# A change to a kernel

A Trainium2 kernel in raw Bass. Each change is traced through the code before it is run; then its result is given, and at the end why.

## The inputs

From the reference program:

~~~python
D_MODEL = 1024
BATCH = 1
SEQ = 512
DEPTH = 2
CHUNK = 64
EPS = 1e-6
MASK_VALUE = -1e30
A_HEADS = 16
A_KV_HEADS = 2
A_GROUP = A_HEADS // A_KV_HEADS
A_HEAD_DIM = 64
A_WINDOW = 128
A_PREV_CHUNKS = A_WINDOW // CHUNK - 1
A_BAND = (A_PREV_CHUNKS + 1) * CHUNK
R_HEADS = 4
R_QK_DIM = 256
R_V_DIM = 256
R_ROPE_BASE = 10000.0
REL_BUCKETS = 32
REL_MAX_DIST = 128
N_GROUPS = 4
EXPERTS_PER_GROUP = 8
N_EXPERTS = N_GROUPS * EXPERTS_PER_GROUP
TOP_K = 2
D_EXPERT = 512
MOE_BLOCK = 128
IN_WIDTHS = (A_HEADS * A_HEAD_DIM, A_KV_HEADS * A_HEAD_DIM, A_KV_HEADS * A_HEAD_DIM,
             R_HEADS * R_QK_DIM, R_HEADS * R_QK_DIM, R_HEADS * R_V_DIM, R_HEADS * R_V_DIM,
             D_MODEL, D_MODEL)
IN_SPLITS = tuple(int(s) for s in np.cumsum(IN_WIDTHS)[:-1])
IN_TOTAL = int(sum(IN_WIDTHS))
kernel_name = "hybrid_swa_retention_hmoe_block"
_drawn_inputs = setup_inputs
def setup_inputs(seed: int = 0) -> dict:
    key = jax.random.key(seed)
    ks = jax.random.split(key, 18)
    def nrm(k, shape, scale):
        return jax.random.normal(k, shape, jnp.float32) * scale
    a_w = A_HEADS * A_HEAD_DIM
    r_w = R_HEADS * R_V_DIM
    return {
        "x": nrm(ks[0], (BATCH, SEQ, D_MODEL), 1.0),
        "rel_bias": nrm(ks[1], (REL_BUCKETS, A_HEADS), 0.5),
        "mix_norm": 1.0 + nrm(ks[2], (DEPTH, D_MODEL), 0.02),
        "w_in": nrm(ks[3], (DEPTH, D_MODEL, IN_TOTAL), D_MODEL ** -0.5),
        "q_norm": 1.0 + nrm(ks[4], (DEPTH, A_HEAD_DIM), 0.02),
        "k_norm": 1.0 + nrm(ks[5], (DEPTH, A_HEAD_DIM), 0.02),
        "sinks": nrm(ks[6], (DEPTH, A_HEADS), 0.5),
        "w_branch_a": nrm(ks[7], (DEPTH, a_w, D_MODEL), a_w ** -0.5),
        "w_branch_b": nrm(ks[8], (DEPTH, r_w, D_MODEL), r_w ** -0.5),
        "w_out": nrm(ks[9], (DEPTH, D_MODEL, D_MODEL), D_MODEL ** -0.5),
        "ffn_norm": 1.0 + nrm(ks[10], (DEPTH, D_MODEL), 0.02),
        "w_router_group": nrm(ks[11], (DEPTH, D_MODEL, N_GROUPS), D_MODEL ** -0.5),
        "w_router_expert": nrm(ks[12], (DEPTH, D_MODEL, N_EXPERTS), D_MODEL ** -0.5),
        "w_gate": nrm(ks[13], (DEPTH, N_EXPERTS, D_MODEL, D_EXPERT), D_MODEL ** -0.5),
        "w_up": nrm(ks[14], (DEPTH, N_EXPERTS, D_MODEL, D_EXPERT), D_MODEL ** -0.5),
        "w_down": nrm(ks[15], (DEPTH, N_EXPERTS, D_EXPERT, D_MODEL), D_EXPERT ** -0.5),
    }
def setup_inputs(seed=0):
    import zlib
    import numpy as np
    out = dict(_drawn_inputs(seed))
    spreads = {}
    factors = {'q_norm': 3.197, 'k_norm': 3.043, 'sinks': 37.024}
    for name, (base, spread) in spreads.items():
        noise = np.random.default_rng([zlib.crc32(name.encode()), seed]).standard_normal(out[name].shape)
        drawn = base * np.exp(spread * noise) if base else spread * noise
        out[name] = __import__('jax').numpy.asarray(drawn.astype(out[name].dtype))
    for name, factor in factors.items():
        out[name] = (out[name] * factor).astype(out[name].dtype)
    return out
~~~

## The kernel

This version passes the check below. Parts that the changes do not touch are left out, as marked.

~~~python
from contextlib import ExitStack
import numpy as np
import concourse.bass as bass
from concourse import mybir
# ... lines 5 to 10 stand in the diff
P = 128
D = 1024
T = 512
DEPTH = 2
KD = D // P
NT = T // P
CHUNK = 64
# ... lines 18 to 20 left out
BUCKETS = 32
NG, NE, F = 4, 32, 512
KF = F // P
BLK = 64
MAXBLK = NE + (2 * T - NE) // BLK + 1
# ... lines 26 to 28 left out
NREL = 192
# ... lines 30 to 37 left out
NCONST = _o
def shape_constants():
# ... lines 40 to 69 left out
    put("iota64", np.arange(BLK, dtype=np.float32)[None, :].repeat(P, 0))
    j = np.arange(NE)
    put("upper64", (j[:, None] < j[None, :]).astype(np.float32) * BLK)
    return c, onehot
# ... lines 74 to 80 stand in the diff
            plan += [(kind, 4 * g + i, chunk) for i in range(4)]
            chunk += 1
# ... lines 83 to 90 stand in the diff
        plan += [("wo", 4 + t, chunk + 1)]
        if t >= 1:
            plan += [("norm2", 2 * (t - 1), None), ("norm2", 2 * (t - 1) + 1, None)]
    plan += [("norm2", 2 * (NT - 1), None), ("norm2", 2 * (NT - 1) + 1, None)]
    chunk += 2
    return plan, chunk
PLAN, NCH = tile_plan()
NTILE = len(PLAN)
# ... lines 99 to 104 left out
for _g, _k in enumerate(("ga", "bra")):
    _s = [n for n, (k, _, _) in enumerate(PLAN) if k == _k][0]
    for _i in range(8):
# ... lines 108 to 116 stand in the diff
    order = {3: RQ, 4: RK, 5: RV, 6: RG, 7: GA, 8: GA + 512, 9: RQ + 512, 10: RK + 512, 11: RV + 512,
             12: RG + 512}
    cols.update(order)
    if i in cols:
        return "in", cols[i]
    return {13: ("bra", 0), 14: ("bra", 512), 15: ("in", GB), 16: ("brb", 0), 17: ("in", GB + 512),
            18: ("brb", 512), 19: ("out", 0), 20: ("out", 512)}[i]
def program(nc, x, rel_bias, mix_norm, w_in, q_norm, k_norm, sinks, w_branch_a, w_branch_b, w_out,
            ffn_norm, w_router_group, w_router_expert, w_gate, w_up, w_down, consts, onehot, out):
    ybuf = nc.dram_tensor("results_by_slot", (MAXBLK * BLK, D), F32, kind="Internal").ap()
# ... lines 127 to 134 stand in the diff
        hn = sb("hn", [P, NT, D])
        hT = sb("hT", [P, KD, T])
        ring = sb("ring", [P, 3, 4096])
        mix = sb("mix", [P, 3, 4096])
# ... lines 139 to 141 left out
        rg = sb("rg", [P, 4, T])
        ST = sb("ST", [P, 1280])
        kT = sb("kT", [P, KV, CHUNK + T])
        v0 = sb("v0", [P, NT, P])
        v1 = sb("v1", [P, NT, P])
        bias = sb("bias", [P, HEADS, BAND])
        cst = sb("cst", [P, NCONST])
        sq = sb("sq", [P, 2, T])
        rr = sb("rr", [P, T])
# ... lines 151 to 157 stand in the diff
        dest = sb("dest", [P, 2, NT], U32)
        bank = [ctx.enter_context(nc.psum_tensor(f"bank{i}", [P, 512], F32)) for i in range(8)]
        def C(name, rows=P):
            o, w = COFF[name]
            return cst[0:rows, o:o + w]
# ... lines 163 to 168 stand in the diff
        rv = rkv[:, 2048:4096].rearrange("p (k t) -> p k t", t=T)
# ... lines 170 to 175 stand in the diff
        act_s, act_g = hT[:, 3, 0:256], hT[:, 3, 256:512]
        act_T = hT[:, 4, 0:256].rearrange("q (j h r) -> q j h r", j=2, h=2)
        sel = PT[:, 0, :, :].rearrange("p a b -> p (a b)").rearrange("p (t s) -> p t s", t=NT)
# ... lines 179 to 198 left out
        w_arr = [sem(f"w_arr{i}") for i in range(6)]
        kv_arr = sem("kv_arr")
        setup_vec = sem("setup_vec")
        setup_pe = sem("setup_pe")
        rel_out = sem("rel_out")
# ... lines 204 to 209 stand in the diff
        ss_done = sem("ss_done")
        sd_done = sem("sd_done")
        hn_done = sem("hn_done")
        hT_a = sem("hT_a")
        hT_v = sem("hT_v")
# ... lines 215 to 219 left out
        v_done = sem("v_done")
# ... lines 221 to 238 left out
        ret_done = sem("ret_done")
        sga_done = sem("sga_done")
        sgb_done = sem("sgb_done")
        mg_done = sem("mg_done")
# ... lines 243 to 260 left out
        y_out = sem("y_out")
        y_in = [sem(f"y_in{p}") for p in range(2)]
        cmb = sem("cmb")
        link_v = sem("link_v")
        link_p = sem("link_p")
        out_st = sem("out_st")
        passed_pe, passed_pl, passed_sp, passed_dv = (sem(f"passed_{e}") for e in ("pe", "pl", "sp", "dv"))
        block = ctx.enter_context(nc.Block())
        @block.sync
        def _(sp):
            for t in range(NT):
                sp.dma_start(X[:, t, :], x[0, t * P:(t + 1) * P, :]).then_inc(x_in, 16)
# ... lines 273 to 275 left out
            def expert_weights(l, e, p, which):
                s = 3 * p + which
                src = (w_gate, w_up, w_down)[which]
                dst = (slot8, slot8, slot4)[which][s]
                src = src[bass.ds(l, 1), bass.ds(e, 1)].rearrange("a b (k q) n -> q (a b k) n", q=P)
                sp.dma_start(dst, src).then_inc(w_arr[s], 16)
            with sp.Fori(0, DEPTH) as l:
                sp.dma_start(gains[:, 0, :], mix_norm[bass.ds(l, 1), :].to_broadcast([P, D])).then_inc(gain_in, 16)
                for h in range(2):
                    sp.dma_start(qg[h * HD:(h + 1) * HD, :], q_norm[bass.ds(l, 1), :].rearrange("a d -> d a"))\
                        .then_inc(gain_in, 16)
                    sp.dma_start(kg[h * HD:(h + 1) * HD, :], k_norm[bass.ds(l, 1), :].rearrange("a d -> d a"))\
                        .then_inc(gain_in, 16)
# ... lines 289 to 297 stand in the diff
                                         w_in[bass.ds(l, 1), :, col:col + HD].rearrange(
                                             "a (k q) n -> q (a k) n", q=P)).then_inc(kv_arr, 16)
                        sp.dma_start(slot8[s][:, :, 256:384],
                                     w_in[bass.ds(l, 1), :, AV:AV + P].rearrange(
                                         "a (k q) n -> q (a k) n", q=P)).then_inc(kv_arr, 16)
                        continue
# ... lines 304 to 316 stand in the diff
                    for p in range(2):
                        n = sp.value_load(nblk[0:1, bass.ds(i * 2 + p, 1)], min_val=1, max_val=8)
                        sp.reg_add(cnt, cnt, n)
                        c = sp.snap(cnt)
                        sp.wait_ge(u_full, c + 1)
                        expert_weights(l, i * 2 + (p + 2), p, 0)
                        expert_weights(l, i * 2 + (p + 2), p, 1)
                        sp.wait_ge(y_full, c + 1)
                        expert_weights(l, i * 2 + (p + 2), p, 2)
# ... lines 326 to 345 stand in the diff
            pl.reg_mov(cnt, 0)
            glob = pl.alloc_register("pl_row")
            with pl.Fori(0, DEPTH) as l:
                def W(s, per, c):
                    pl.wait_ge(s, l * per + c)
                pairs = 0
                n_raw = 0
                for n, (kind, i, _) in enumerate(PLAN):
                    if kind in ("rq", "rk"):
                        n_raw += 1
                    if kind in ("rq", "rk") and i % 2 == 1:
# ... lines 357 to 362 stand in the diff
                        W(link_p, 48, 6 * pairs + 2)
                        pl.tensor_tensor(a, a, C("cos"), ALU.mult).then_inc(link_p, 1)
                        pl.tensor_tensor(b, b, C("cos"), ALU.mult).then_inc(link_p, 1)
                        W(link_p, 48, 6 * pairs + 4)
                        pl.tensor_tensor(a, a, rot[:, 0, :], ALU.subtract).then_inc(link_p, 1)
                        pl.tensor_tensor(b, b, rot[:, 1, :], ALU.add).then_inc(link_p, 1)
                        W(link_p, 48, 6 * pairs + 6)
                        pairs += 1
                        pl.sem_inc(rot_done, 1)
                    u = n - FIRST_R
                    if 0 <= u < UNITS:
                        W(dn_done, UNITS, u + 1)
                        pl.sem_inc(passed_pl, 1)
                        for hh in range(2):
# ... lines 377 to 383 stand in the diff
                    "a (k q) n -> q (a k) n", q=P)).then_inc(gain2_in, 16)
                pl.dma_start(gains[:, 1, :], ffn_norm[bass.ds(l, 1), :].to_broadcast([P, D])).then_inc(gain2_in, 16)
                pl.wait_ge(zero_out, 16 * (MAXBLK * BLK // P - 1))
                W(routed, 1, 1)
                pl.sem_inc(passed_pl, 1)
                pl.reg_mov(glob, 0)
                with pl.Fori(0, NE) as e:
                    nb = pl.value_load(nblk[0:1, bass.ds(e, 1)], min_val=1, max_val=8)
                    with pl.Fori(0, nb):
# ... lines 393 to 395 left out
                        pl.dma_start(ybuf[bass.ds(g * BLK, BLK), :].rearrange("r (h c) -> h r c", h=2), yrow)\
                            .then_inc(y_out, 16)
# ... lines 398 to 400 left out
                pl.wait_ge(y_out, c * 16 + 16)
                pl.sem_inc(passed_pl, 1)
                for t in range(NT):
                    if t >= 2:
                        W(cmb, 2 * NT, 2 * (t - 2) + 2)
                        pl.sem_inc(passed_pl, 1)
                    for k in range(2):
                        pl.indirect_dma_start(gathered[:, 4 * (t % 2) + 2 * k:4 * (t % 2) + 2 * k + 2, :]
# ... lines 409 to 415 stand in the diff
                pe.sem_inc(credit, 1)
            pe.wait_ge(const_in, 16 * 3)
# ... lines 418 to 423 left out
            with pe.Fori(0, DEPTH) as l:
                def W(s, per, c):
                    pe.wait_ge(s, l * per + c)
# ... lines 427 to 438 left out
                def logits(u):
# ... lines 440 to 444 left out
                    pe.sem_inc(passed_pe, 1)
# ... lines 446 to 477 left out
                def scores(h, part):
                    hl = h % 2
# ... lines 480 to 493 left out
                def ret_out(h, e):
                    hl = h % 2
# ... lines 496 to 516 left out
                for n, (kind, i, ch) in enumerate(PLAN):
                    b = n % NB_PJ
                    ps = bank[b]
                    W(free[b], BANK_USES[b], bank_n[b] + 1)
                    bank_n[b] += 1
                    if kind in ("norm", "norm2"):
                        t, half = i // 2, i % 2
                        W(hn_done, 2 * NT, NT * (kind == "norm2") + t + 1)
                        for k in range(4):
                            ins = pe.transpose(ps[:, k * P:(k + 1) * P], hn[:, t, (4 * half + k) * P:
# ... lines 527 to 578 stand in the diff
                        if m >= 1:
                            W(sq_r, 10, m)
                            head_mean(1, [(C("blk64"), sq[:, (m - 1) % 2, :])])
# ... lines 582 to 587 left out
                    if 1 <= u < UNITS + 1:
                        turn(u - 1)
                    if 2 <= u < UNITS + 2:
# ... lines 591 to 598 stand in the diff
                        ins = pe.matmul(bank[4][:, t * 36:(t + 1) * 36], hT[:, k, t * P:(t + 1) * P], wr[:, k, :],
                                        start=(k == 0), stop=(k == KD - 1))
                ins.then_inc(rt_full, 1)
# ... lines 602 to 614 left out
                pe.sem_inc(passed_pe, 1)
# ... lines 616 to 634 left out
                with pe.Fori(0, NE // 2) as i:
                    for p in range(2):
                        nb = pe.value_load(nblk[0:1, bass.ds(i * 2 + p, 1)], min_val=1, max_val=8)
                        with pe.Fori(0, nb):
                            c = pe.snap(cnt)
                            q = pe.snap(prep)
                            for s in (3 * p, 3 * p + 1):
                                base_use = SLOT_MIX[s] if p == 0 else 0
                                pe.wait_ge(w_arr[s], l * (16 * SLOT_USES[s]) + i * 16 + 16 * (base_use + 1))
# ... lines 644 to 660 left out
                            pe.wait_ge(w_arr[s], l * (16 * SLOT_USES[s]) + i * 16 + 16 * (base_use + 1))
# ... lines 662 to 670 left out
        def _(ac):
# ... lines 672 to 675 left out
            ac.wait_ge(setup_vec, 1)
            ac.dma_start(rel_dram, small_rel(ST)[:, None, :].to_broadcast([HEADS, CHUNK, NREL])).then_inc(rel_out, 16)
            ac.wait_ge(rel_out, 16)
# ... lines 679 to 685 stand in the diff
            ac.reg_mov(cnt, 0)
            ac.reg_mov(prep, 0)
            with ac.Fori(0, DEPTH) as l:
                def W(s, per, c):
                    ac.wait_ge(s, l * per + c)
                def squares(which, t):
                    ac.activation(sq[:, :, :].rearrange("p a t -> p (a t)"), X[:, t, :], ACT.Square,
                                  accum_out=ss[:, t:t + 1]).then_inc(ss_done, 1)
# ... lines 694 to 707 left out
                    W(x_ready, NT, t + 1)
                    squares(0, t)
# ... lines 710 to 723 stand in the diff
                        dst = qTv[:, i, :] if kind == "aq" else kT[:, i, CHUNK:CHUNK + T]
                        ac.activation(dst, ps[:, :], ACT.Copy).then_inc(raw, 1)
                        m = i if kind == "aq" else 8 + i
                        W(raw, 10, m + 1)
                        ac.sem_inc(free[b], 1)
                        if m >= 1:
# ... lines 730 to 735 stand in the diff
                        m = [q for q in range(NTILE) if PLAN[q][0] in ("rq", "rk")].index(n)
                        ac.activation(dst, ps[:, :], ACT.Copy).then_inc(rraw, 1)
                        W(rraw, 16, m + 1)
                        ac.sem_inc(free[b], 1)
                    if kind == "rv":
                        W(full, NTILE, n + 1)
                        ac.activation(rv[:, i % 4, :], ps[:, :], ACT.Copy).then_inc(rv_done, 1)
                        W(rv_done, 8, i + 1)
                        ac.sem_inc(free[b], 1)
                    if kind == "rg":
# ... lines 746 to 750 left out
                        ac.activation(rg[:, i % 4, :], ps[:, :], ACT.Silu).then_inc(rg_done, 1)
                        W(rg_done, 8, i + 1)
                        ac.sem_inc(free[b], 1)
                    if kind == "ga":
                        W(full, NTILE, n + 1)
                        ac.activation(merged[:, i, :], ps[:, :], ACT.Sigmoid).then_inc(sga_done, 1)
                        W(sga_done, 8, i + 1)
# ... lines 758 to 769 stand in the diff
                    if 1 <= u < UNITS + 1:
                        v = u - 1
# ... lines 772 to 801 left out
                def take_rows():
                    q = ac.snap(prep)
                    ac.wait_ge(row_full, q + 2)
                    ac.activation(xrow, bank[0][:, :], ACT.Copy).then_inc(row_done, 1)
                    ac.reg_add(prep, prep, 1)
                take_rows()
                with ac.Fori(0, NE) as e:
                    nb = ac.value_load(nblk[0:1, bass.ds(e, 1)], min_val=1, max_val=8)
                    with ac.Fori(0, nb):
# ... lines 811 to 815 left out
                        ac.wait_ge(y_out, c * 16 + 16)
                        ac.activation(yrow, bank[4][:, :], ACT.Copy).then_inc(y_done, 1)
                        ac.reg_add(cnt, cnt, 1)
        @block.vector
        def _(dv):
            pe_copy = bank[7][0:HEADS, 0:NREL]
            dv.wait_ge(setup_pe, 1)
# ... lines 823 to 829 stand in the diff
                dv.sem_inc(free[b], 1)
            cnt = dv.alloc_register("dv_blocks")
# ... lines 832 to 834 left out
            with dv.Fori(0, DEPTH) as l:
                n_link = [0]
                def W(s, per, c):
                    dv.wait_ge(s, l * per + c)
                def link(ins):
                    n_link[0] += 1
                    ins.then_inc(link_v, 1)
                    dv.wait_ge(link_v, l * DVE_LINKS + n_link[0])
# ... lines 843 to 855 left out
                def evacuated(b, ins):
                    link(ins)
                    dv.sem_inc(free[b], 1)
                def qk_norm(m):
                    W(n_root, 14, m + 1)
                    link(dv.reciprocal(rr[:, :], rr[:, :]))
                    dst = qTv[:, m, :] if m < 8 else kT[:, m - 8, CHUNK:CHUNK + T]
                    dv.scalar_tensor_tensor(out=dst, in0=dst, scalar=qg if m < 8 else kg, in1=rr[:, :],
                                            op0=ALU.mult, op1=ALU.mult).then_inc(qk_done, 1)
# ... lines 865 to 877 stand in the diff
                        W(raw, 10, m + 1)
                        if m >= 2:
                            W(n_full, 14, m - 1)
                        src = qTv[:, i, :] if kind == "aq" else kT[:, i, CHUNK:CHUNK + T]
                        dv.tensor_tensor(sq[:, m % 2, :], src, src, ALU.mult).then_inc(sq_r, 1)
                        if m >= 1:
# ... lines 884 to 898 stand in the diff
                        W(sga_done, 8, 8)
                        dv.tensor_tensor(merged[:, i, :], merged[:, i, :], ps[:, :], ALU.mult).then_inc(mg_done, 1)
                        W(mg_done, 16, i + 1)
                        dv.sem_inc(free[b], 1)
# ... lines 903 to 913 stand in the diff
                        W(x_done, 8, i + 1)
                        dv.sem_inc(free[b], 1)
# ... lines 916 to 921 left out
                    if 0 <= u < UNITS:
# ... lines 923 to 932 left out
                        for hh in range(2):
                            ins = dv.tensor_tensor(Su[:, hh, :], bank[4 - 2 * hh][:, 0:BAND], bias[:, 2 * t + hh, :],
                                                   ALU.add)
                        link(ins)
                        dv.sem_inc(lg_read, 1)
# ... lines 938 to 942 left out
                        dv.tensor_tensor(es[:, c2], sk, nm[:, c2], ALU.add).then_inc(mx_done, 1)
# ... lines 944 to 948 left out
                    if n in RET_AT:
                        h, k = RET_AT[n]
                        o = COFF["decay"][0] + T * h
                        for part in {0: [0], 1: [1, 2]}.get(k, []):
# ... lines 953 to 955 left out
                            for n_, mt in enumerate(RS_PARTS[part]):
                                w = T - P * mt
                                off = 0 if n_ == 0 else T - P * RS_PARTS[part][0]
                                ins = dv.tensor_tensor(ST[:, ST_OFF[mt]:ST_OFF[mt] + w],
                                                       bank[6 + part % 2][:, off:off + w], cst[:, o:o + w], ALU.mult)
                            ins.then_inc(st_done, 1)
                        if k == 3:
# ... lines 963 to 965 left out
                            for e in range(2):
                                link(dv.tensor_tensor(rqv[:, 2 * h + e, :], bank[7 - e][:, :], rr[:, :], ALU.mult))
                                dv.tensor_tensor(rqv[:, 2 * h + e, :], rqv[:, 2 * h + e, :],
                                                 rg[:, 2 * (h % 2) + e, :], ALU.mult).then_inc(ret_done, 1)
# ... lines 970 to 983 left out
                dv.sem_inc(rt_act, 1)
# ... lines 985 to 996 left out
                dv.tensor_tensor(AA, A1, A2, ALU.add).then_inc(rt_vec, 1)
                link(dv.tensor_tensor(dn, m2, m1, ALU.subtract))
                W(rt_act, 4, 2)
                dv.sem_inc(rt_act, 1)
# ... lines 1001 to 1006 left out
                dv.sem_inc(rt_vec, 1)
# ... lines 1008 to 1024 left out
                dv.sem_inc(rt_vec, 1)
                dv.sem_inc(routed, 1)
                def select(q):
# ... lines 1028 to 1034 left out
                    dv.tensor_tensor(sel, seq[0], seq[1], ALU.add).then_inc(sel_done, 1)
                    dv.tensor_scalar(ahead, ahead, -float(BLK), None, ALU.add).then_inc(sel_link, 1)
                    dv.wait_ge(sel_link, n * 3 + 3)
                    dv.sem_inc(passed_dv, 1)
                def take_turned():
                    q = dv.snap(prep)
                    dv.wait_ge(xt_full, q + 1)
                    dv.tensor_copy(hT[:, 2, :], bank[1][:, :]).then_inc(xt_done, 1)
# ... lines 1043 to 1046 left out
                with dv.Fori(0, NE) as e:
                    nb = dv.value_load(nblk[0:1, bass.ds(e, 1)], min_val=1, max_val=8)
                    with dv.Fori(0, nb):
                        c = dv.snap(cnt)
                        dv.wait_ge(sg_done, c + 1)
                        dv.tensor_tensor(act_g, act_s, bank[2][:, 256:512], ALU.mult).then_inc(ac_done, 1)
                        dv.wait_ge(at_full, c + 1)
                        dv.tensor_copy(hT[:, 4, 0:256], bank[3][:, 0:256]).then_inc(aT_done, 1)
                        take_turned()
                        dv.reg_add(cnt, cnt, 1)
                for t in range(NT):
                    W(y_in[t % 2], 64, 32 * (t // 2) + 32)
                    for k in range(2):
                        yr = gathered[:, 4 * (t % 2) + 2 * k:4 * (t % 2) + 2 * k + 2, :].rearrange("p a t -> p (a t)")
                        dv.scalar_tensor_tensor(out=X[:, t, :], in0=yr, scalar=w12[:, k, t:t + 1], in1=X[:, t, :],
                                                op0=ALU.mult, op1=ALU.add).then_inc(cmb, 1)
# ... lines 1063 to 1069 left out
def kernel(**inputs):
# ... lines 1071 to 1074 left out
    for name in _INS:
        a = np.ascontiguousarray(inputs[name])
        arrays[f"in_{name}"] = a
        args.append(nc.dram_tensor(f"in_{name}", a.shape, mybir.dt.from_np(a.dtype), kind="ExternalInput").ap())
    arrays["in_consts"], arrays["in_onehot"] = shape_constants()
    args.append(nc.dram_tensor("in_consts", (P, NCONST), F32, kind="ExternalInput").ap())
    args.append(nc.dram_tensor("in_onehot", (BUCKETS, NREL), F32, kind="ExternalInput").ap())
    args.append(nc.dram_tensor("out_x", (1, T, D), F32, kind="ExternalOutput").ap())
# ... lines 1083 to 1085 left out
~~~

## The check

Each version is built for the chip and then run in the instruction-level simulator with its race detector on. The run must end, and the outputs must be finite and agree with the reference within bounds. A version can fail by a data race, a semaphore race, a deadlock, NaN or inf, wrong values, a read of memory that it has not written, or a refusal by the build. The simulator fills memory that was never written with NaN and refuses most reads of bytes that still belong to an earlier tile.

## Change 1, to the kernel above

~~~diff
--- before.py
+++ after.py
@@ -5,6 +5,7 @@
 F32 = mybir.dt.float32
 I32 = mybir.dt.int32
 U32 = mybir.dt.uint32
+F32R = mybir.dt.float32r
 ALU = mybir.AluOpType
 ACT = mybir.ActivationFunctionType
 AX = mybir.AxisListType.X
@@ -74,7 +75,7 @@
 def tile_plan():
     plan = [("norm", i, None) for i in range(KD)]
     plan += [("aq", i, i // 4) for i in range(8)]
-    plan += [("ak", i, 2) for i in range(2)] + [("av", 0, 2), ("avs", 0, 2)]
+    plan += [("ak", i, 2) for i in range(2)] + [("av", 2, 2), ("vturn", 0, None), ("vturn", 1, None)]
     chunk = 3
     for g in range(2):
         for kind in ("rq", "rk", "rv", "rg"):
@@ -83,8 +84,8 @@
         plan += [("ga" if g == 0 else "bra", i, chunk + i // 4) for i in range(8)]
         chunk += 2
     for c in range(2):
-        for i in range(4):
-            plan += [("gb", 4 * c + i, chunk), ("brb", 4 * c + i, chunk + 1)]
+        plan += [("gb", 4 * c + i, chunk) for i in range(4)]
+        plan += [("brb", 4 * c + i, chunk + 1) for i in range(4)]
         chunk += 2
     plan += [("wo", i, chunk) for i in range(4)]
     for t in range(NT):
@@ -108,9 +109,24 @@
         RET_AT[_s + _i] = (2 * _g + _i // 4, _i % 4)
 ST_OFF = [0, 512, 896, 1152]
 RS_PARTS = [[0], [1], [2, 3]]
-SLOT_MIX = [7, 7, 6]
+SPLIT = ("aq", "ak", "av", "rq", "rk", "rv", "rg", "ga", "gb")
+def split_plan():
+    tasks, last = [], [-1] * 4
+    for n, (kind, i, ch) in enumerate(PLAN):
+        if kind not in SPLIT:
+            continue
+        pieces = [i % 4] if kind != "rv" else (list(range(4)) if i % 4 == 0 else [])
+        for q in pieces:
+            tasks.append((ch, q, n, max(last[q] + 1, n - 2)))
+        for q in ([i % 4] if kind != "rv" else range(4)):
+            last[q] = n
+    return tasks
+TASKS = split_plan()
+SLOT_MIX = [10, 10, 0]
 SLOT_USES = [s + NE // 2 for s in SLOT_MIX] + [NE // 2] * 3
-DVE_LINKS = 255
+def chunk_use(ch):
+    return ch // 2 + 1 - (ch % 2 == 0 and ch > 2)
+DVE_LINKS = 262
 CHUNK_END = [max(n for n, (_, _, c) in enumerate(PLAN) if c == i) + 1 for i in range(NCH)]
 def mixer_chunk_source(i):
     cols = {0: AQ, 1: AQ + 512}
@@ -127,8 +143,12 @@
     rel_dram = nc.dram_tensor("relative_bias", (HEADS, CHUNK, NREL), F32, kind="Internal").ap()
     ctx = ExitStack()
     with ctx:
+        place = {}
         def sb(name, shape, dt=F32):
+            place[name] = -(-nc.sbuf_base // 32) * 32
             return ctx.enter_context(nc.sbuf_tensor(name, shape, dt))
+        def as_r(name, shape):
+            return nc.alloc_sbuf_tensor_at(name + "_r", shape, F32R, offset=place[name])
         def sem(name):
             return ctx.enter_context(nc.semaphore(name))
         X = sb("X", [P, NT, D])
@@ -151,7 +171,7 @@
         rot = sb("rot", [P, 2, T])
         S = sb("S", [P, 2, 2, BAND])
         PT = sb("PT", [P, 2, 2, BAND])
-        sgb = sb("sgb", [P, 2, T])
+        v_T = ST[:, 0:CHUNK + T]
         wr = S[:, :, :, :].rearrange("p a b c -> p (a b c)")[:, 0:KD * (NG + NE)].rearrange("p (k n) -> p k n", k=KD)
         small = sb("small", [P, 160])
         nblk = sb("nblk", [1, NE], I32)
@@ -163,6 +183,11 @@
         merged = hn[:, :, :].rearrange("p a (b t) -> p (a b) t", t=T)
         gathered = merged
         merged2 = rkv.rearrange("p (k t) -> p k t", t=T)
+        X_r, hT_r, ring_r = as_r("X", [P, NT, D]), as_r("hT", [P, KD, T]), as_r("ring", [P, 3, 4096])
+        hT_low = X_r[:, :, :].rearrange("p t (k q) -> p t k q", k=KD)
+        low_r = [ring_r[:, s, :].rearrange("p (k n) -> p k n", k=KD) for s in range(2)]
+        high_r = ring_r[:, 2, :].rearrange("p (k n) -> p k n", k=KD)
+        high = ring[:, 2, :].rearrange("p (k n) -> p k n", k=KD)
         qTv = qT.rearrange("p (k t) -> p k t", t=T)
         rqv = rqT.rearrange("p (k t) -> p k t", t=T)
         rk = rkv[:, 0:2048].rearrange("p (k t) -> p k t", t=T)
@@ -170,6 +195,7 @@
         slots = [ring[:, 0, :], ring[:, 1, :], ring[:, 2, :], qT, rqT, rkv]
         slot8 = [s.rearrange("p (k n) -> p k n", k=KD) for s in slots]
         slot4 = [s.rearrange("p (k n) -> p k n", k=KF) for s in slots]
+        sgb = rg
         gains = rg[:, :, :].rearrange("p (a b) t -> p a (b t)", a=2)
         xrow, yrow = hT[:, 0, :], hT[:, 1, :]
         xTe = hT[:, 2, :].rearrange("q (j h r) -> q j h r", j=4, h=2)
@@ -204,6 +230,10 @@
         bias_in = sem("bias_in")
         ms_in = sem("ms_in")
         zero_out = sem("zero_out")
+        hi_done = sem("hi_done")
+        lo_done = sem("lo_done")
+        x_back = sem("x_back")
+        vT_done = sem("vT_done")
         full = sem("full")
         free = [sem(f"free{b}") for b in range(NB_PJ)]
         x_ready = sem("x_ready")
@@ -289,9 +319,14 @@
                 sp.dma_start(sinkB, sinks[bass.ds(l, 1), :].to_broadcast([P, HEADS])).then_inc(gain_in, 16)
                 sp.wait_ge(y_full, sp.snap(cnt) + 1)
                 for i in range(NCH):
-                    s = i % 3
-                    if i >= 3:
-                        sp.wait_ge(full, l * NTILE + CHUNK_END[i - 3])
+                    s = i % 2
+                    if i >= 2:
+                        sp.wait_ge(full, l * NTILE + CHUNK_END[i - 2])
+                    if i == NCH - 2:
+                        sp.sem_inc(passed_sp, 1)
+                        sp.wait_ge(out_st, l * 16 * NT + 16)
+                        for t in range(NT):
+                            sp.dma_start(X[:, t, :], out[0, t * P:(t + 1) * P, :]).then_inc(x_back, 16)
                     if i == 2:
                         for j, col in enumerate((AK, AK, AK + HD, AK + HD)):
                             sp.dma_start(slot8[s][:, :, j * HD:(j + 1) * HD],
@@ -304,13 +339,10 @@
                     name, col = mixer_chunk_source(i)
                     sp.dma_start(slot8[s], dram[name][bass.ds(l, 1), :, col:col + 512].rearrange(
                         "a (k q) n -> q (a k) n", q=P)).then_inc(w_arr[s], 16)
-                for w in range(3):
-                    sp.wait_ge(full, l * NTILE + CHUNK_END[NCH - 3 + w])
-                    expert_weights(l, 0, 0, w)
-                for w in range(3):
-                    if w == 2:
-                        sp.wait_ge(full, l * NTILE + CHUNK_END[NCH - 1])
-                    expert_weights(l, 1, 1, w)
+                expert_weights(l, 0, 0, 2)
+                for e, w, ch in ((1, 0, NCH - 3), (1, 1, NCH - 3), (0, 1, NCH - 2), (0, 0, NCH - 1), (1, 2, NCH - 1)):
+                    sp.wait_ge(full, l * NTILE + CHUNK_END[ch])
+                    expert_weights(l, e, e, w)
                 sp.wait_ge(routed, l + 1)
                 sp.sem_inc(passed_sp, 1)
                 with sp.Fori(0, NE // 2 - 1) as i:
@@ -326,20 +358,16 @@
                 for e in range(NE - 2, NE):
                     n = sp.value_load(nblk[0:1, e:e + 1], min_val=1, max_val=8)
                     sp.reg_add(cnt, cnt, n)
-            for t in range(NT):
-                sp.wait_ge(cmb, 2 * NT * (DEPTH - 1) + 2 * t + 2)
-                sp.dma_start(out[0, t * P:(t + 1) * P, :], X[:, t, :]).then_inc(out_st, 16)
-            sp.wait_ge(out_st, 16 * NT)
         @block.gpsimd
         def _(pl):
             links = [0]
-            pl.memset(sgb[:, :, :], 0.0).then_inc(ms_in, 1)
+            pl.memset(rot[:, :, :], 0.0).then_inc(ms_in, 1)
             pl.memset(kT[:, :, 0:CHUNK], 0.0).then_inc(ms_in, 1)
-            pl.memset(v1[0:CHUNK, 0, :], 0.0).then_inc(ms_in, 1)
             pl.memset(eps, EPS).then_inc(ms_in, 1)
-            pl.wait_ge(ms_in, 4)
-            pl.wait_ge(kv_arr, 80)
-            zero = sgb[:, :, :].rearrange("p a t -> p (a t)")
+            pl.wait_ge(ms_in, 3)
+            pl.wait_ge(w_arr[1], 16)
+            pl.dma_start(out[0], x[0]).then_inc(out_st, 16)
+            zero = rot[:, :, :].rearrange("p a t -> p (a t)")
             for i in range(MAXBLK * BLK // P):
                 pl.dma_start(ybuf[i * P:(i + 1) * P, :], zero).then_inc(y_out if i == 0 else zero_out, 16)
             cnt = pl.alloc_register("pl_blocks")
@@ -357,6 +385,9 @@
                         buf = rqv if kind == "rq" else rk
                         j = i - 1 if kind == "rq" else (i - 1) % 4
                         a, b = buf[:, j, :], buf[:, j + 1, :]
+                        if pairs == 0:
+                            pl.wait_ge(zero_out, 16 * (MAXBLK * BLK // P - 1))
+                            pl.wait_ge(y_out, 16)
                         W(rraw, 16, n_raw)
                         pl.tensor_tensor(rot[:, 0, :], b, C("sin"), ALU.mult).then_inc(link_p, 1)
                         pl.tensor_tensor(rot[:, 1, :], a, C("sin"), ALU.mult).then_inc(link_p, 1)
@@ -377,7 +408,7 @@
                             ins = pl.tensor_scalar(S[:, u % 2, hh, :], S[:, u % 2, hh, :],
                                                    rden[:, 2 * (u % 2) + hh:2 * (u % 2) + hh + 1], None, ALU.mult)
                         ins.then_inc(pr_done, 1)
-                W(ret_done, 8, 8)
+                W(mg_done, 16, 16)
                 pl.dma_start(wr[:, :, 0:NG], w_router_group[bass.ds(l, 1)].rearrange(
                     "a (k q) n -> q (a k) n", q=P)).then_inc(gain2_in, 16)
                 pl.dma_start(wr[:, :, NG:NG + NE], w_router_expert[bass.ds(l, 1)].rearrange(
@@ -409,7 +440,11 @@
                                               .rearrange("p a t -> p (a t)"), None, ybuf,
                                               bass.IndirectOffsetOnAxis(ap=dest[:, k, t:t + 1], axis=0))\
                             .then_inc(y_in[t % 2], 16)
-                W(cmb, 2 * NT, 2 * NT)
+                for t in range(NT):
+                    W(cmb, 2 * NT, 2 * t + 2)
+                    pl.sem_inc(passed_pl, 1)
+                    pl.dma_start(out[0, t * P:(t + 1) * P, :], X[:, t, :]).then_inc(out_st, 16)
+            pl.wait_ge(out_st, 16 * NT * DEPTH + 16)
         @block.tensor
         def _(pe):
             for credit in (row_full, u_full, y_full):
@@ -527,52 +562,50 @@
                                                                             (4 * half + k + 1) * P], C("ident"))
                         ins.then_inc(full, 1)
                         continue
-                    s = ch % 3
-                    first = n == 0 or PLAN[n - 1][2] != ch
-                    if first or kind in ("gb", "brb"):
-                        if ch == 2:
-                            W(kv_arr, 80, 80)
-                        else:
-                            use = ch // 3 + 1 if s < 2 else ch // 3
-                            W(w_arr[s], 16 * SLOT_USES[s], 16 * use)
+                    if kind == "vturn":
+                        W(vT_done, 2, 2)
+                        for t in range(NT):
+                            o = t * P + CHUNK * (1 - i)
+                            ins = pe.transpose(ps[:, t * P:(t + 1) * P], v_T[:, o:o + P], C("ident"))
+                        ins.then_inc(full, 1)
+                        continue
+                    s = ch % 2
+                    if kind in SPLIT:
+                        W(lo_done, len(TASKS), max(j for j, task in enumerate(TASKS) if task[2] <= n) + 1)
+                    elif PLAN[n - 1][2] != ch:
+                        W(w_arr[s], 16 * SLOT_USES[s], 16 * chunk_use(ch))
                     if kind == "aq" and i == 0:
-                        W(hT_a, 8, 4)
-                        W(hT_v, 8, 4)
-                    src = hT
+                        W(hT_v, 12, 8)
+                    src = None
                     if kind in ("bra", "brb"):
                         src = qTv if kind == "bra" else rqv
                         if kind == "bra":
                             W(at_done, UNITS, UNITS)
                         if kind == "brb" and i == 0:
-                            W(ret_done, 8, 8)
+                            W(mg_done, 16, 16)
                     if kind == "wo" and i == 0:
                         W(mg_done, 16, 16)
                     wt = slot8[s]
                     col = (i % 4) * P
                     for k in range(KD):
-                        st, sp_ = (k == 0), (k == KD - 1)
-                        if kind in ("av", "avs"):
-                            break
-                        if kind == "ak":
-                            ins = pe.matmul(ps[:, :], wt[:, k, i * P:(i + 1) * P], hT[:, k, :], start=st, stop=sp_)
-                        elif kind in ("rv", "wo"):
-                            lhs = hT if kind == "rv" else merged2
+                        first, last = (k == 0), (k == KD - 1)
+                        if kind in SPLIT:
+                            for j, (wl, hl) in enumerate(((0, 0), (0, 1), (1, 0))):
+                                w = (high_r, low_r[s])[wl]
+                                w = w[:, k, :] if kind == "rv" else w[:, k, col:col + P]
+                                if kind == "rv":
+                                    t = i % 4
+                                    v = hT_low[:, t, k, :] if hl else hT_r[:, k, t * P:(t + 1) * P]
+                                    ins = pe.matmul(ps[:, :], v, w, start=first and j == 0, stop=last and j == 2)
+                                else:
+                                    v = hT_low[:, :, k, :] if hl else hT_r[:, k, :]
+                                    ins = pe.matmul(ps[:, :], w, v, start=first and j == 0, stop=last and j == 2)
+                        elif kind == "wo":
                             t = i % 4
-                            ins = pe.matmul(ps[:, :], lhs[:, k, t * P:(t + 1) * P], wt[:, k, :], start=st, stop=sp_)
+                            ins = pe.matmul(ps[:, :], merged2[:, k, t * P:(t + 1) * P], wt[:, k, :],
+                                            start=first, stop=last)
                         else:
-                            ins = pe.matmul(ps[:, :], wt[:, k, col:col + P], src[:, k, :], start=st, stop=sp_)
-                    if kind == "av":
-                        for t in range(NT):
-                            for k in range(KD):
-                                ins = pe.matmul(ps[:, t * P:(t + 1) * P], hT[:, k, t * P:(t + 1) * P],
-                                                wt[:, k, 256:384], start=(k == 0), stop=(k == KD - 1))
-                    if kind == "avs":
-                        for t in range(NT):
-                            lo = max(t * P - CHUNK, 0)
-                            hi = t * P + CHUNK
-                            for k in range(KD):
-                                ins = pe.matmul(ps[P - (hi - lo):P, t * P:(t + 1) * P], hT[:, k, lo:hi],
-                                                wt[:, k, 256:384], start=(k == 0), stop=(k == KD - 1))
+                            ins = pe.matmul(ps[:, :], wt[:, k, col:col + P], src[:, k, :], start=first, stop=last)
                     ins.then_inc(full, 1)
                     if kind in ("aq", "ak"):
                         m = i if kind == "aq" else 8 + i
@@ -591,8 +624,8 @@
                         values(u - 2)
                     if n in RET_AT:
                         ret_step(*RET_AT[n])
-                W(hT_a, 8, 8)
-                W(hT_v, 8, 8)
+                W(hT_a, 12, 12)
+                W(hT_v, 12, 12)
                 W(gain2_in, 48, 48)
                 for t in range(NT):
                     for k in range(KD):
@@ -679,7 +712,7 @@
             for hh in range(2):
                 skew = bass.AP(rel_dram.tensor, CHUNK - 1, [[NREL - 1, CHUNK], [CHUNK * NREL, HEADS], [1, BAND]])
                 ac.dma_start(bias[CHUNK * hh:CHUNK * (hh + 1), :, :], skew).then_inc(bias_in, 16)
-            ac.wait_ge(ms_in, 4)
+            ac.wait_ge(ms_in, 3)
             ac.sem_inc(row_done, 1)
             cnt = ac.alloc_register("ac_blocks")
             prep = ac.alloc_register("ac_prepared")
@@ -710,14 +743,30 @@
                 for n, (kind, i, ch) in enumerate(PLAN):
                     b = n % NB_PJ
                     ps = bank[b]
+                    for j, (c, q, _, at) in enumerate(TASKS):
+                        if at == n:
+                            if c == 2:
+                                W(kv_arr, 80, 80)
+                            else:
+                                W(w_arr[c % 2], 16 * SLOT_USES[c % 2], 16 * chunk_use(c))
+                            war = [m for m in range(n) if PLAN[m][0] in SPLIT]
+                            if war:
+                                W(full, NTILE, war[-1] + 1)
+                            ac.activation(high_r[:, :, q * P:(q + 1) * P], slot8[c % 2][:, :, q * P:(q + 1) * P],
+                                          ACT.Copy).then_inc(hi_done, 1)
                     if kind == "wo" and i >= 4:
                         W(x_done, 8, i + 1)
                         squares(1, i - 4)
-                    if kind in ("norm", "norm2") and i % 2 == 1:
+                    if kind == "norm":
+                        W(full, NTILE, n + 1)
+                        k0, t = 4 * (i % 2), i // 2
+                        ac.activation(hT_r[:, k0:k0 + 4, t * P:(t + 1) * P],
+                                      ps[:, :].rearrange("p (k t) -> p k t", t=P), ACT.Copy).then_inc(hT_a, 1)
+                    if kind == "norm2" and i % 2 == 1:
                         W(full, NTILE, n + 1)
                         ac.activation(hT[:, 4:8, (i // 2) * P:(i // 2 + 1) * P],
                                       ps[:, :].rearrange("p (k t) -> p k t", t=P), ACT.Copy).then_inc(hT_a, 1)
-                        ac.wait_ge(hT_a, l * 8 + (4 if kind == "norm2" else 0) + i // 2 + 1)
+                        W(hT_a, 12, 8 + i // 2 + 1)
                         ac.sem_inc(free[b], 1)
                     if kind in ("aq", "ak"):
                         W(full, NTILE, n + 1)
@@ -730,6 +779,10 @@
                             root()
                     if kind == "av":
                         root()
+                        W(full, NTILE, n + 1)
+                        ac.activation(v_T[:, CHUNK:], ps[:, :], ACT.Copy).then_inc(vT_done, 1)
+                        W(vT_done, 2, 2)
+                        ac.sem_inc(free[b], 1)
                     if kind in ("rq", "rk"):
                         W(full, NTILE, n + 1)
                         dst = rqv[:, i, :] if kind == "rq" else rk[:, i % 4, :]
@@ -758,12 +811,11 @@
                         ac.sem_inc(free[b], 1)
                     if kind == "gb":
                         W(full, NTILE, n + 1)
-                        if i == 0:
-                            ac.wait_ge(zero_out, 16 * (MAXBLK * BLK // P - 1))
-                            ac.wait_ge(y_out, 16)
-                        if i >= 2:
-                            W(mg_done, 16, 8 + i - 1)
-                        ac.activation(sgb[:, i % 2, :], ps[:, :], ACT.Sigmoid).then_inc(sgb_done, 1)
+                        if i >= 4:
+                            W(mg_done, 16, 8 + i - 3)
+                        else:
+                            W(ret_done, 8, 8)
+                        ac.activation(sgb[:, i % 4, :], ps[:, :], ACT.Sigmoid).then_inc(sgb_done, 1)
                         W(sgb_done, 8, i + 1)
                         ac.sem_inc(free[b], 1)
                     u = n - FIRST_R
@@ -823,7 +875,7 @@
             dv.tensor_copy(small_rel(ST), pe_copy).then_inc(setup_vec, 1)
             dv.wait_ge(rel_out, 16)
             dv.wait_ge(const_in, 48)
-            dv.wait_ge(ms_in, 4)
+            dv.wait_ge(ms_in, 3)
             dv.wait_ge(x_in, 16 * NT)
             dv.sem_inc(x_ready, NT)
             for b in range(NB_PJ):
@@ -865,13 +917,29 @@
                 for n, (kind, i, ch) in enumerate(PLAN):
                     b = n % NB_PJ
                     ps = bank[b]
+                    for j, (c, q, _, at) in enumerate(TASKS):
+                        if at == n:
+                            W(hi_done, len(TASKS), j + 1)
+                            piece = slot8[c % 2][:, :, q * P:(q + 1) * P]
+                            dv.tensor_tensor(low_r[c % 2][:, :, q * P:(q + 1) * P], piece, high[:, :, q * P:(q + 1) * P], ALU.subtract)\
+                                .then_inc(lo_done, 1)
                     if kind in ("norm", "norm2") and i % 2 == 0:
                         normalise(kind == "norm2", i // 2)
-                    if kind in ("norm", "norm2") and i % 2 == 0:
+                    if kind == "norm":
+                        k0, t = 4 * (i % 2), i // 2
+                        if i == 0:
+                            dv.wait_ge(out_st, l * 16 * NT + 16)
+                        W(ss_done, 2 * NT, t + 1)
+                        W(hT_a, 12, i + 1)
+                        link(dv.tensor_tensor(hT_low[:, t, k0:k0 + 4, :], ps[:, :].rearrange("p (k t) -> p k t", t=P),
+                                              hT[:, k0:k0 + 4, t * P:(t + 1) * P], ALU.subtract))
+                        dv.sem_inc(hT_v, 1)
+                        dv.sem_inc(free[b], 1)
+                    if kind == "norm2" and i % 2 == 0:
                         W(full, NTILE, n + 1)
                         dv.tensor_copy(hT[:, 0:4, (i // 2) * P:(i // 2 + 1) * P],
                                        ps[:, :].rearrange("p (k t) -> p k t", t=P)).then_inc(hT_v, 1)
-                        dv.wait_ge(hT_v, l * 8 + (4 if kind == "norm2" else 0) + i // 2 + 1)
+                        W(hT_v, 12, 8 + i // 2 + 1)
                         dv.sem_inc(free[b], 1)
                     if kind in ("aq", "ak"):
                         m = i if kind == "aq" else 8 + i
@@ -884,15 +952,12 @@
                             qk_norm(m - 1)
                     if kind == "av":
                         qk_norm(9)
-                        W(full, NTILE, n + 1)
-                        dv.tensor_copy(v0[:, :, :].rearrange("p a b -> p (a b)"), ps[:, :]).then_inc(v_done, 1)
-                        W(v_done, 2, 1)
-                        dv.sem_inc(free[b], 1)
-                    if kind == "avs":
-                        W(full, NTILE, n + 1)
-                        link(dv.tensor_copy(v1[CHUNK:P, 0, :], ps[CHUNK:P, 0:P]))
-                        dv.tensor_copy(v1[:, 1:NT, :].rearrange("p a b -> p (a b)"), ps[:, P:]).then_inc(v_done, 1)
-                        W(v_done, 2, 2)
+                        dv.memset(v_T[:, 0:CHUNK], 0.0).then_inc(vT_done, 1)
+                    if kind == "vturn":
+                        W(full, NTILE, n + 1)
+                        dv.tensor_copy((v0, v1)[i][:, :, :].rearrange("p a b -> p (a b)"), ps[:, :])\
+                            .then_inc(v_done, 1)
+                        W(v_done, 2, i + 1)
                         dv.sem_inc(free[b], 1)
                     if kind == "bra":
                         W(full, NTILE, n + 1)
@@ -903,11 +968,12 @@
                     if kind == "brb":
                         W(full, NTILE, n + 1)
                         W(sgb_done, 8, i + 1)
-                        evacuated(b, dv.tensor_tensor(sgb[:, i % 2, :], sgb[:, i % 2, :], ps[:, :], ALU.mult))
-                        dv.tensor_tensor(merged2[:, i, :], merged[:, i, :], sgb[:, i % 2, :], ALU.add)\
+                        evacuated(b, dv.tensor_tensor(sgb[:, i % 4, :], sgb[:, i % 4, :], ps[:, :], ALU.mult))
+                        dv.tensor_tensor(merged2[:, i, :], merged[:, i, :], sgb[:, i % 4, :], ALU.add)\
                             .then_inc(mg_done, 1)
                     if kind == "wo":
                         W(full, NTILE, n + 1)
+                        W(x_back, 16 * NT, 16 * NT)
                         t, c0 = i % 4, 512 * (i // 4)
                         dv.tensor_tensor(X[:, t, c0:c0 + 512], X[:, t, c0:c0 + 512], ps[:, :], ALU.add)\
                             .then_inc(x_done, 1)
~~~

### Trace

1. The diff, hunk by hunk.
 - `F32R` is added.
 - Plan: `av` becomes one tile with i=2, `avs` becomes two `vturn`; four `gb` now precede four `brb`.
 - `TASKS`, `SLOT_MIX=[10,10,0]`, `chunk_use`, `DVE_LINKS` 255 to 262.
 - `as_r` aliases over X, hT, ring; `sgb` becomes `rg`; `v_T` lies in ST; `high` is ring slot 2.
 - New semaphores `hi_done`, `lo_done`, `x_back`, `vT_done`.
 - SP: two ring slots, reload of X from `out`, new expert prefetch order, final store moved.
 - Pool: zeros come from `rot`, x is copied to `out`, the `wr` load waits on `mg_done`, X is stored each layer.
 - PE: `vturn`, split matmuls, waits on `hT_v`/`hT_a` 12, and for `brb` the wait `W(ret_done, 8, 8)` becomes `W(mg_done, 16, 16)`.
 - ACT: the high pieces, hT_r, v_T, `gb` gating.
 - DVE: the low pieces, hT_low, `vturn`, `brb` into `sgb[i % 4]`, the `x_back` wait.

2. Tile numbers. norm 0-7, aq 8-15, ak 16-17, av 18, vturn 19-20, rq 21-24, rk 25-28, rv 29-32, rg 33-36, ga 37-44. Chunks: 0-2, 3-6, ga 7-8, 9-12, bra 13-14, gb 15, brb 16, gb 17, brb 18, wo 19-20, so NCH=21. Odd chunks 1..19 are 10 loads on slot 1. Even chunks without the kv chunk 2 are 0,4,..,20, also 10. `chunk_use(4)`=2, `chunk_use(20)`=10, `chunk_use(19)`=10. The counts agree with `SLOT_MIX`.

3. Link count. Eight norm tiles each add one `link`, and `avs` removed one: 255+8-1=262. This agrees.

4. Can a high piece be overwritten while PE reads it? `at = max(last[q]+1, n-2)`: aq0 gives 6, aq4 gives 10, rq0 gives 19. rv at n=29 gives pieces at 27, 27, 28, 29; rg gives 33, 33, 33, 34. ACT first runs `W(full, NTILE, war[-1] + 1)`, which covers every split tile before n. For rg at 33 that is tile 32, the last rv. The low pieces are written in place after `W(hi_done, len(TASKS), j + 1)`, and PE waits `lo_done` for every task with `task[2] <= n`. No overlap, and no cycle, since `at <= n` for each task.

5. Does the ring refill collide? Chunk i waits `full` for `CHUNK_END[i - 2]`. Chunk 4, needed at 23, waits for tile 18; chunk 2, needed at 14, waits for tile 11. Both are past by then. Pool's `pl.wait_ge(w_arr[1], 16)` is met by chunk 1's load; chunk 3's load follows the consumption of chunk 1, so its increments cannot stand in for the first load's.

6. Is X safe under hT_low? DVE writes X[:, t] after `W(ss_done, 2 * NT, t + 1)` and after `hT_a` i+1, which follows the transposes of hn. At i=0 it waits `out_st` l*64+16: 16 in layer 0, and 80 in layer 1, which is the first copy plus four stores. The reload at i=19 waits for CHUNK_END[17], the last gb and so the last reader of hT_low. `W(x_back, 16 * NT, 16 * NT)` guards wo. This closes.

7. v_T. The zeros fill columns 0:64 and ACT fills 64:576. `o = t*P + CHUNK*(1-i)` gives 64 for v0, and 0 for v1, whose first 64 rows are zeros. The last read ends at 3*128+64+128=576. PE waits `vT_done` 2. In bounds and written.

8. sgb over rg. ACT writes it for i<4 after `ret_done` 8, and for i>=4 after `mg_done` 8+i-3. For i=4 that is 9, brb 0, the earlier user of sgb[0]. Tile gb 4 follows brb 0-3 in the plan, so this order is possible provided brb 0 can run. `gains[:, 1, :]` shares rg, and Pool now loads it after `mg_done` 16, when sgb is dead.

9. Can brb 0 run? PE, before the first matmul of brb 0, now executes:
 `if kind == "brb" and i == 0: W(mg_done, 16, 16)`.
 In layer 0 this needs mg_done >= 16. The printed increments are two: the bra tiles, `...ALU.mult).then_inc(mg_done, 1)`, eight in all (`W(mg_done, 16, i + 1)` follows each), and the brb tiles, `dv.tensor_tensor(merged2[:, i, :], ...).then_inc(mg_done, 1)`, eight in all.
 A brb increment on DVE is preceded by `W(full, NTILE, n + 1)` for that same brb tile, and `full` is raised by PE's own last matmul of the tile. PE stands at brb 0, so full stays at n.

10. Could mg_done reach 16 in some other way? The per-layer stride of 16 matches 8+8: bra waits i+1 up to 8, ACT's gb wait uses 8+i-3, and wo asks for 16 once all brb tiles are through. The value at PE's wait is therefore 8. The wait stands under `kind in ("bra", "brb")`, before the k loop, and brb is not in `SPLIT`, so the path is taken. The PE queue cannot pass a wait.

11. Who else is held? DVE waits `full` for brb 0, Pool waits `mg_done` 16 before loading wr, and ACT can take at most two more high pieces before it waits for `full`. Nobody can raise mg_done. The cycle is PE on mg_done, DVE on full, PE.

12. Does anything fail before that? The F32R operands are written as F32R by ACT (`high_r`, `hT_r`) and DVE (`low_r`, `hT_low`), and each matmul pairs F32R with F32R. The Trainium skill gives no rule against them. Removing the sgb buffer frees space. The zero source `rot` is guarded at pairs 0 by `zero_out` and `y_out`. No earlier fault shows.

13. Forecast: splitting, slots and X reload hold in the printed lines. PE's wait for sixteen merges before the first brb matmul needs eight merges that only brb tiles can make. It is met on every schedule in layer 0, so the run should stop there in a deadlock. A build refusal over the aliased float32r tensors is a weak alternative.

Verdict before the run: it deadlocks (chance of passing: 3 in 100).

### Result

The version read memory that it had not written, or went out of bounds.

~~~text
RuntimeError: Attempt to read data for sbuf tensor hT (id: 8) accessed memory that's potentially conflicting with
  - hT_r_50 (line 151, 
~~~

## Trying a fix

The message, cut after "line 151,", refuses a read through `hT` of bytes belonging to `hT_r_50`, the alias that the change's `as_r` allocates. For a `norm` tile ACT writes `hT_r[:, k0:k0+4, ...]`; after `W(hT_a, 12, i + 1)` DVE's new subtraction reads those bytes as `hT[:, k0:k0+4, ...]`. The wait orders them, but the owner is wrong. `high` repeats the slip: ACT writes `high_r` through `ring_r`, DVE reads through `ring`. Each read must use the tensor that wrote it; dropping the aliases would drop the float32r split. A second fault lies behind: steps 9 to 11 show PE's `brb` wait for `mg_done` 16 stopping at 8. It needs `rqv`, which `ret_done` 8 announces.

~~~diff
--- before.py
+++ after.py
@@ -188,5 +188,5 @@
         low_r = [ring_r[:, s, :].rearrange("p (k n) -> p k n", k=KD) for s in range(2)]
         high_r = ring_r[:, 2, :].rearrange("p (k n) -> p k n", k=KD)
-        high = ring[:, 2, :].rearrange("p (k n) -> p k n", k=KD)
+        high = high_r
         qTv = qT.rearrange("p (k t) -> p k t", t=T)
         rqv = rqT.rearrange("p (k t) -> p k t", t=T)
@@ -583,5 +583,5 @@
                             W(at_done, UNITS, UNITS)
                         if kind == "brb" and i == 0:
-                            W(mg_done, 16, 16)
+                            W(ret_done, 8, 8)
                     if kind == "wo" and i == 0:
                         W(mg_done, 16, 16)
@@ -933,5 +933,5 @@
                         W(hT_a, 12, i + 1)
                         link(dv.tensor_tensor(hT_low[:, t, k0:k0 + 4, :], ps[:, :].rearrange("p (k t) -> p k t", t=P),
-                                              hT[:, k0:k0 + 4, t * P:(t + 1) * P], ALU.subtract))
+                                              hT_r[:, k0:k0 + 4, t * P:(t + 1) * P], ALU.subtract))
                         dv.sem_inc(hT_v, 1)
                         dv.sem_inc(free[b], 1)
~~~

Both subtractions now read through the names that wrote the bytes, and the first `brb` tile can run once retention is done. Later plain reads of `X`, `hT` and `ring` follow complete plain rewrites: the reload, `norm2` and the weight loads. No count or space total changes. The risks are a refusal of float32 mixed with float32r inputs on DVE, or a race in the left-out lines that the stop hid. A pass is more likely than not. Chance of passing: 72 in 100.

The patched version passed the check.

The run confirms the two renamed reads and the `ret_done` wait together, not on a chip, and no hunk alone. The renamed reads keep the same bytes and order, so they only satisfy the ownership check; the new gate removes the hang. Of the change only PE's `mg_done` wait before `brb` is taken back; the float32r split stays. "Complete plain rewrites" is false for chunk 2: its load ends at `256:384`, though its three pieces read no further.

## Why change 1 failed

The rule is the stated check's: most reads of bytes under a tensor that does not own them are refused, and a semaphore does not move ownership. Before the change `hT` was written and read under one name. On a chip this read, placed after its wait, gets the written bytes; by the code only the checker objects. For the second fault, a wait may not count increments that need the waiter's own later work. It would hang a chip; `W(ret_done, 8, 8)` prevented it.

The trace in hindsight. Step 12 went wrong: "No earlier fault shows". It examined float32r matmul operands and their writers, but passed over reads by DVE under the other name of an alias. The diff prints the write to `hT_r` and the DVE read of `hT` in norm tile 0, long before brb 0. Step 6 quoted exactly that `hT_a` wait, and settled only the order. Step 4 likewise passed `high`, written through `high_r`.

Steps 9 to 11 describe a real second fault: the count of eight bra merges against a wait for sixteen is right, and the patched version removes it with `W(ret_done, 8, 8)`. The failing run never reached it, as the read of `hT` came first, so step 13 was wrong to forecast that the run would stop in that deadlock, and wrong to say that the splitting holds in the printed lines.

One detail of step 11 is also false: ACT can take three more high pieces, not at most two. The tasks of gb 4, 5 and 6 stand at tiles 75, 76 and 77, their `full` wait (tile 72) is already met, and the piece at 77 comes before the `W(full, NTILE, n + 1)` of gb 4. The cycle between PE and DVE is unaffected.

To carry over. When a change gives an SBUF tensor a second name at the same offset, list for each read the name under which the bytes were last written; a semaphore between writer and reader does not satisfy the simulator's ownership check. Do this before ranking a later deadlock first.
